# Transformer trunk of gated feed-forward, attention and state-space layers, 256 tokens

A Trainium2 kernel in Tile, and a series of changes to it. Each change is traced through the code, then its result is given.

The kernel keeps the hidden state `h` in SBUF and runs feed-forward, attention, feed-forward, feed-forward, state-space and feed-forward layers over it. Weights stream in as 1024-column units: `Weights` loads each into a `raw` slot, splits it into `hi` and `lo` parts, and hands the units out in packed order through `take` and `free`. TensorE sums high and low products in PSUM banks drawn from the tags `mm` and `sb`, with `tp` for transposes and smaller products, while VectorE and ScalarE evacuate and apply activations and GpSimd helps to normalise. Smaller jobs, such as `norm_job`, `attend`, `ssd` and `gate`, are generators that `tick` interleaves with the matmuls and `need` forces to finish. Tracked tile dependencies and slot waits order the engines.

## The kernel

This version passes the check below.

~~~python
from contextlib import ExitStack, nullcontext
import concourse.bass as bass
import concourse.tile as tile
from concourse import mybir
from concourse.masks import make_identity
from concourse._compat import with_exitstack
F32 = mybir.dt.float32
F32R = mybir.dt.float32r
AF = mybir.ActivationFunctionType
ALU = mybir.AluOpType
AX = mybir.AxisListType
P = 128
S = 256
D = 1024
KT = D // P
DFF = 2816
NFT = DFF // P
HD = 64
EPS = 1e-6
BIG = 1.0e30
NB = 8
RAW = 4
PF = 4
TAIL = 4
L_N0, L_N1, L_NX = 6.5, 3.0, 16.5
HIGH = 300
WARM = 6
CONV = 0
L_HEAD, L_FG, L_SM, L_PT = 7.0, 20.0, 5.0, 2.5
L_DT, L_GATE, L_S0, L_S1, L_S2, L_S3, L_SD = 18.0, 7.0, 2.0, 6.0, 1.0, 2.0, 6.0
WIN = 3
C_FL = 0
C_DT = C_FL + KT * 32
C_CW = C_DT + KT * 32
C_CB = C_CW + 24 * 4
C_QA = C_CB + 24
C_KA = C_QA + 1
C_QF = C_KA + 1
C_KF = C_QF + 1
C_FB = C_KF + 1
C_DB = C_FB + 1
C_AL = C_DB + 1
NSM = C_AL + 1
HK = NFT - 2
DOWN = [(c, k) for k0, k1 in ((0, HK), (HK, NFT)) for c in range(2) for k in range(k0, k1)]
START = [(b, k) for k in range(KT - 2) for b in range(4)]
START += [(b, k) for b in range(4) for k in range(KT - 2, KT)]
DOWN += [(c, k) for c in range(2, KT) for k in range(NFT)]
class Weights:
    def __init__(self, nc, raw, hl, src):
        self.nc, self.raw, self.hl, self.src = nc, raw, hl, src
        self.n = src.shape[0]
        self.loaded = self.split = self.next = self.freed = 0
        self.raws, self.parts = {}, {}
    def load(self, upto):
        while self.loaded < min(upto, self.n):
            t = self.raw.tile([P, 1024], F32, tag="raw", name="raw")
            if self.loaded:
                self.nc.sync.dma_start(t, self.src[self.loaded])
            self.raws[self.loaded] = t
            self.loaded += 1
    def convert(self):
        u = self.split
        self.load(u + RAW)
        w = self.raws.pop(u)
        hi = self.hl.tile([P, 1024], F32R, tag="hi", name="hi")
        lo = self.hl.tile([P, 1024], F32R, tag="lo", name="lo")
        self.split += 1
        self.parts[u] = (hi, lo)
        n = 1024 if u > 1 else 512 if u else 256
        for c in range(0, 1024, n):
            if c == 512:
                yield
            cs = slice(c, c + n)
            self.nc.scalar.copy(hi[:, cs], w[:, cs])
            self.nc.vector.tensor_tensor(lo[:, cs], w[:, cs], hi[:, cs].bitcast(F32), ALU.subtract)
        yield
    def ahead(self, upto):
        upto = min(upto, self.freed + NB, self.n)
        while self.split < upto:
            for _ in self.convert():
                pass
    def take(self):
        u = self.next
        self.next += 1
        self.ahead(u + 1 + PF)
        assert u < self.split
        return self.parts.pop(u)
    def free(self, n=1):
        self.freed += n
@with_exitstack
def tile_trunk(ctx, tc, x, wp, sm, gains, ssm_norm, sinks, dskip, out):
    nc = tc.nc
    V, A, G, T = nc.vector, nc.scalar, nc.gpsimd, nc.tensor
    cp = ctx.enter_context(tc.tile_pool(name="cp", bufs=1))
    raw = ctx.enter_context(tc.tile_pool(name="rawp", bufs=RAW))
    hl = ctx.enter_context(tc.tile_pool(name="hlp", bufs=NB))
    st = ctx.enter_context(tc.tile_pool(name="stp", bufs=4))
    ps = ctx.enter_context(tc.tile_pool(name="psp", bufs=4, space=bass.MemoryType.PSUM))
    pt = ctx.enter_context(tc.tile_pool(name="ptp", bufs=2, space=bass.MemoryType.PSUM))
    pb_ = ctx.enter_context(tc.tile_pool(name="pbp", bufs=2, space=bass.MemoryType.PSUM))
    dr = ctx.enter_context(tc.tile_pool(name="drp", bufs=1, space=bass.MemoryType.DRAM))
    def bank():
        return ps.tile([P, 512], F32, tag="mm", name="mm")
    def sbank():
        return pb_.tile([P, 512], F32, tag="sb", name="sb")
    def tbank():
        return pt.tile([P, 512], F32, tag="tp", name="tp")
    h = cp.tile([P, KT, S], F32, name="h")
    gn = cp.tile([P, 6 * KT], F32, name="gn")
    smt = cp.tile([P, NSM], F32, name="smt")
    W = Weights(nc, raw, hl, wp)
    nc.scalar.dma_start(gn, gains)
    W.load(1)
    for c0, c1 in ((0, 256), (256, 1024)):
        nc.sync.dma_start(W.raws[0][:, c0:c1], wp[0, :, c0:c1])
    for k0, k1 in ((0, 1), (1, 2), (2, 4), (4, 6), (6, 8)):
        nc.scalar.dma_start(h[:, k0:k1, :], x[:, k0:k1, :])
    W.load(RAW)
    idle = cp.tile([P, P], F32, name="idle")
    V.memset(idle, 0.0)
    warm = tbank()
    for _ in range(WARM):
        T.matmul(warm[:, 0:P], idle, idle, start=True, stop=True)
    ident = cp.tile([P, P], F32, name="ident")
    make_identity(nc, ident)
    mhalf = cp.tile([P, 8], F32, name="mhalf")
    V.memset(mhalf, -0.5)
    one2 = cp.tile([P, 2], F32, name="one2")
    V.memset(one2, 1.0)
    A.activation(one2, one2, AF.Copy)
    xhl = cp.tile([P, KT, 2, S], F32R, name="xhl")
    xh, xl = xhl[:, :, 0, :], xhl[:, :, 1, :]
    bg, due, deps = [], {}, {}
    now = [0.0]
    def step(g):
        try:
            due[g] = now[0] + (next(g) or 0.0)
        except StopIteration:
            if g in bg:
                bg.remove(g)
    def post(*gens, delay=0.0, after=()):
        for g in gens:
            due[g] = now[0] + delay
            deps[g] = after
            bg.append(g)
    def tick(dt):
        now[0] += dt
        ready = [g for g in bg if not any(d in bg for d in deps[g])]
        for g in ready[:WIN]:
            if due[g] <= now[0]:
                step(g)
    def need(*gens):
        for g in gens:
            if g in bg:
                need(*deps[g])
            while g in bg:
                step(g)
    def split_evac(dh, dl, src):
        i = A.copy(dh, src)
        V.tensor_tensor(dl, src, dh.bitcast(F32), ALU.subtract)
        return i
    def rstd_of(ssq, n, add=None):
        r = st.tile([P, n], F32, tag="rstd", name="rstd")
        if add is None:
            G.tensor_scalar(r, ssq, EPS, None, ALU.add)
        else:
            G.tensor_scalar(r, ssq, add, EPS, ALU.add, ALU.add)
        G.tensor_tensor(r, r, mhalf[:, 0:n], ALU.pow)
        return r
    sqa = cp.tile([P, S], F32, name="sqa")
    rn = {}
    def refresh(k, norm, sq=True):
        g = gn[:, norm * KT + k : norm * KT + k + 1]
        i = A.activation(xh[:, k, :], h[:, k, :], AF.Copy, scale=g)
        V.scalar_tensor_tensor(xl[:, k, :], h[:, k, :], g, xh[:, k, :].bitcast(F32),
                               ALU.mult, ALU.subtract)
        if sq:
            squares(k)
        return i
    def squares(k):
        q = cp.tile([P, S], F32, tag="sq", name="sqb", bufs=3) if k else sqa
        A.activation(q, h[:, k, :], AF.Square, scale=1.0 / 32.0)
        if k:
            G.tensor_tensor(sqa, sqa, q, ALU.add)
    def norm_job(high=HIGH):
        b = tbank()
        for t in range(2):
            for e in range(2):
                c = t * P + e * 64
                T.matmul(b[e * 64 : e * 64 + 64, 2 * t : 2 * t + 2], sqa[:, c : c + 64], one2,
                         start=True, stop=True)
        with tc.high_priority(offset=high) if high else nullcontext():
            r = st.tile([P, 2], F32, tag="rn", name="rn")
            V.tensor_scalar(r, b[:, 0:4:2], EPS, None, ALU.add)
            G.tensor_tensor(r, r, mhalf[:, 0:2], ALU.pow)
        yield L_N1
        b = tbank()
        for t in range(2):
            T.matmul(b[:, t * P : (t + 1) * P], r[:, t : t + 1].broadcast_to([P, P]), ident,
                     start=True, stop=True)
        with tc.high_priority(offset=high) if high else nullcontext():
            rB = cp.tile([P, S], F32, tag="rB", name="rB", bufs=2)
            A.copy(rB, b[:, 0:S])
        rn[0], rn[1] = r, rB
        yield
    def post_norm(delay=L_N0, high=HIGH):
        j = norm_job(high)
        post(j, delay=delay)
        return j
    def rb2():
        return rn[1][:, None, :].broadcast_to([P, 2, S])
    def pairs(acc):
        return acc.rearrange("p (k c) -> p k c", k=2)
    def mm_a(acc, sh, sl_, wh, wl, start, stop):
        T.matmul(acc, sh, wh, start=start, stop=False)
        T.matmul(acc, sh, wl, start=False, stop=False)
        T.matmul(acc, sl_, wh, start=False, stop=stop)
    def mm_b(acc, wh, wl, mh, ml, start, stop):
        T.matmul(acc, wh, mh, start=start, stop=False)
        T.matmul(acc, wh, ml, start=False, stop=False)
        T.matmul(acc, wl, mh, start=False, stop=stop)
    def chunk(nk=2, nu=4):
        accs = [bank(), bank()]
        n = 1024 // nk
        for j in range(nu):
            wh, wl = W.take()
            for t in range(2):
                ts_ = slice(t * P, (t + 1) * P)
                for i in range(nk):
                    k = j * nk + i
                    ws = slice(i * n, (i + 1) * n)
                    mm_a(accs[t][:, 0:n], xh[:, k, ts_], xl[:, k, ts_], wh[:, ws], wl[:, ws],
                         k == 0, k == KT - 1)
                tick(1.3)
            W.free()
        return accs
    def pair_t(first=False):
        acc = bank()
        us = [None, None]
        runs = [(0, 0, 6), (1, 0, 6), (0, 6, 8), (1, 6, 8)] if first else [(0, 0, 8), (1, 0, 8)]
        for q, k0, k1 in runs:
            if us[q] is None:
                us[q] = W.take()
            wh, wl = us[q]
            for k in range(k0, k1):
                ks = slice(k * P, (k + 1) * P)
                mm_b(acc[:, q * S : (q + 1) * S], wh[:, ks], wl[:, ks], xh[:, k, :], xl[:, k, :],
                     (q, k) == (0, 0), (q, k) == (1, KT - 1))
                if k % 2:
                    tick(0.65)
            if k1 == KT:
                W.free()
        return acc
    def proj_out(order, hi_of, lo_of, norm, before=None):
        accs = [bank() for _ in range(4)]
        n = len(order)
        def mm(u, i, b):
            k = order[i]
            for e in range(2):
                c = slice((2 * b + e) * P, (2 * b + e + 1) * P)
                mm_b(accs[b][:, e * S : (e + 1) * S], u[0][:, c], u[1][:, c], hi_of(k), lo_of(k),
                     i == 0 and e == 0, i == n - 1 and e == 1)
            tick(0.65)
        for i in range(n - TAIL):
            if before is not None:
                before(i)
            u = W.take()
            for b in range(4):
                mm(u, i, b)
            W.free()
        if before is not None:
            for i in range(n - TAIL, n):
                before(i)
        us = [W.take() for _ in range(TAIL)]
        for b in range(4):
            for q, i in enumerate(range(n - TAIL, n)):
                mm(us[q], i, b)
                if b == 3:
                    W.free()
            with tc.high_priority(offset=HIGH):
                hv = h[:, 2 * b : 2 * b + 2, :].rearrange("p k c -> p (k c)")
                V.tensor_tensor(hv, accs[b], hv, ALU.add)
                refresh(2 * b, norm)
                refresh(2 * b + 1, norm)
        return post_norm()
    def run(u, blocks):
        def cut(j):
            return slice(j * P, (j + 1) * P)
        for acc, j, m, first, _ in blocks:
            T.matmul(acc, u[0][:, cut(j)], m.rearrange("p e c -> p (e c)"), start=first, stop=False)
            tick(0.23)
        for acc, j, m, _, last in blocks:
            T.matmul(acc[:, 0:S], u[1][:, cut(j)], m[:, 0, :], start=False, stop=last)
            tick(0.12)
    def column(acc):
        run(W.take(), [(acc, k, xhl[:, k], k == 0, k == KT - 1) for k in range(KT)])
        W.free()
    def ffn(nj, norm, ready=3):
        with tc.tile_pool(name="ffp", bufs=1, reuse_waits="tile") as fp:
            ht = fp.tile([P, NFT, 2, S], F32R, name="ht")
            def total(acc, tag):
                b_ = fp.tile([P, S], F32, tag="lo" + tag, name="lo" + tag, bufs=2)
                A.copy(b_, acc[:, S : 2 * S])
                t_ = fp.tile([P, S], F32, tag="sum" + tag, name="sum" + tag, bufs=4)
                V.tensor_tensor(t_, acc[:, 0:S], b_, ALU.add)
                return t_
            def gate(s_):
                V.tensor_tensor(s_, s_, rn[1], ALU.mult)
                A.activation(s_, s_, AF.Silu)
                V.tensor_tensor(s_, s_, rn[1], ALU.mult)
            def up(f, t_, s_):
                V.tensor_tensor(t_, t_, s_, ALU.mult)
                split_evac(ht[:, f, 0, :], ht[:, f, 1, :], t_)
            accs = [sbank(), sbank(), bank(), bank()]
            for n in range(0, len(START), 4):
                if n % 8 == 0:
                    u = W.take()
                run(u, [(accs[b], (n + j) % 8, xhl[:, k], k == 0, k == KT - 1)
                        for j, (b, k) in enumerate(START[n : n + 4])])
                if n % 8 == 4:
                    W.free()
                for b, k in START[n : n + 4]:
                    if k == KT - 1:
                        accs[b] = total(accs[b], "gu"[b % 2])
            late = [(0, accs[0], accs[1]), (1, accs[2], accs[3])]
            def finish():
                q, a, b = late.pop(0)
                gate(a)
                up(q, b, a)
            for f in range(2, NFT):
                g_, u_ = bank(), bank()
                column(g_)
                if f == ready:
                    need(nj)
                if f >= ready and late:
                    finish()
                s_ = total(g_, "g")
                ahead = not late
                if ahead:
                    gate(s_)
                column(u_)
                t_ = total(u_, "u")
                if ahead:
                    up(f, t_, s_)
                else:
                    late.append((f, s_, t_))
                    if f >= ready:
                        finish()
                if f == 10 and norm == 1:
                    nc.sync.dma_start(smt, sm)
            accs, blocks = {}, []
            for n, (d, k) in enumerate(DOWN):
                if n % 8 == 0:
                    u = W.take()
                if k == 0:
                    accs[d] = bank()
                blocks.append((accs[d], n % 8, ht[:, k], k == 0, k == NFT - 1))
                if n % 8 == 7 or k == NFT - 1:
                    run(u, blocks)
                    blocks = []
                if n % 8 == 7:
                    W.free()
                if k == NFT - 1:
                    with tc.high_priority(offset=HIGH):
                        for e in range(2):
                            V.scalar_tensor_tensor(h[:, d, :], accs[d][:, e * S : (e + 1) * S], 0.5,
                                                   h[:, d, :], ALU.mult, ALU.add)
                        if norm is None:
                            nc.sync.dma_start(out[:, d, :], h[:, d, :])
                        else:
                            refresh(d, norm)
            return None if norm is None else post_norm()
    def split_small(pool, c0, n, tag, bufs):
        a = pool.tile([P, 2, n], F32R, tag=tag, name="wsm", bufs=bufs)
        A.copy(a[:, 0, :], smt[:, c0 : c0 + n])
        V.tensor_tensor(a[:, 1, :], smt[:, c0 : c0 + n], a[:, 0, :].bitcast(F32), ALU.subtract)
        return a[:, 0, :], a[:, 1, :]
    def small_proj(w2):
        acc = bank()
        o = acc[0:32, 0:S]
        wh, wl = w2
        for k in range(KT):
            ksl = slice(k * 32, (k + 1) * 32)
            T.matmul(o, wh[:, ksl], xh[:, k, :], start=(k == 0), stop=False)
            T.matmul(o, wh[:, ksl], xl[:, k, :], start=False, stop=False)
            T.matmul(o, wl[:, ksl], xh[:, k, :], start=False, stop=(k == KT - 1))
        return o
    def log1p_exp(q, xb):
        l, e, u = q
        A.activation(e, xb, AF.Abs)
        i = A.activation(e, e, AF.Exp, scale=-1.0)
        V.tensor_scalar(u, e, 1.0, None, ALU.add)
        A.activation(l, u, AF.Ln)
        V.scalar_tensor_tensor(e, u, 1.0, e, ALU.subtract, ALU.subtract)
        V.reciprocal(u, u)
        V.tensor_tensor(e, e, u, ALU.mult)
        V.tensor_tensor(l, l, e, ALU.subtract)
        return i
    def attention(nj, norm):
        with ExitStack() as es:
            ap = es.enter_context(tc.tile_pool(name="atp", bufs=1, reuse_waits="tile"))
            kfT = ap.tile([P, 4, S], F32, name="kfT")
            qfT = ap.tile([P, 4, S], F32, name="qfT")
            qaT = ap.tile([P, 4, S], F32, name="qaT")
            kaT = ap.tile([P, 2, S], F32, name="kaT")
            vf = ap.tile([P, 2, 512], F32, name="vf")
            va = ap.tile([P, 2, P], F32, name="va")
            oh = ap.tile([P, 8, S], F32R, name="oh")
            ol = ap.tile([P, 8, S], F32R, name="ol")
            fbc = ap.tile([P, 8, S], F32, name="fbc")
            nb0 = ap.tile([P, 8, P], F32, name="nb0")
            fq = ap.tile([P, 2, 32], F32, name="fq")
            snk = ap.tile([P, 8], F32, name="snk")
            msk = ap.tile([P, 2, P], F32, name="msk")
            wfl = split_small(ap, C_FL, KT * 32, "wfl", 1)
            nc.sync.dma_start(snk, sinks.partition_broadcast(P))
            V.memset(msk, 0.0)
            G.affine_select(out=msk[:, 0, :], in_=msk[:, 0, :], pattern=[[1, P]],
                            compare_op=ALU.is_ge, fill=BIG, base=-1, channel_multiplier=-1)
            G.affine_select(out=msk[:, 1, :], in_=msk[:, 1, :], pattern=[[-1, P]],
                            compare_op=ALU.is_ge, fill=BIG, base=0, channel_multiplier=1)
            def head_norm(acc, nh, dst, gcol, t, dup=1):
                w = nh * HD
                sq = ap.tile([P, 512], F32, tag="sq", name="sq", bufs=2)
                A.activation(sq[:, 0:w], acc[:, 0:w], AF.Square, scale=rs8[:, t : t + 1])
                ssq = st.tile([P, 8], F32, tag="hss", name="hss")
                V.tensor_reduce(ssq[:, 0:nh], sq[:, 0:w].rearrange("p (n d) -> p n d", n=nh),
                                AX.X, ALU.add)
                r = rstd_of(ssq[:, 0:nh], nh)
                G.tensor_scalar(r, r, rn[0][:, t : t + 1], None, ALU.mult)
                av = acc[:, 0:w].rearrange("p (n d) -> p n d", n=nh)
                hv = ap.tile([P, 512], F32, tag="hv", name="hv", bufs=2)
                for q in range(dup):
                    o_ = hv[:, 0 : w * dup].rearrange("p (n q d) -> p n q d", n=nh, q=dup)[:, :, q, :]
                    V.tensor_tensor(o_, av, r[:, :, None].broadcast_to([P, nh, HD]), ALU.mult)
                yield L_HEAD
                b = tbank()
                nt = w * dup // P
                for k in range(nt):
                    T.transpose(b[:, k * P : (k + 1) * P], hv[:, k * P : (k + 1) * P], ident)
                A.activation(dst[:, 0:nt, t * P : (t + 1) * P],
                             b[:, 0 : nt * P].rearrange("p (k c) -> p k c", k=nt),
                             AF.Copy, scale=smt[:, gcol : gcol + 1])
                yield
            def forget(acc):
                q = ap.tile([32, 4, S], F32, name="fq4")
                xb, l, lf, one = (q[:, i, :] for i in range(4))
                V.tensor_tensor(xb, acc, rn[1][0:32, :], ALU.mult)
                V.tensor_scalar(xb, xb, smt[0:32, C_FB : C_FB + 1], None, ALU.add)
                log1p_exp((l, lf, one), xb)
                V.scalar_tensor_tensor(lf, xb, 0.0, l, ALU.min, ALU.subtract)
                G.memset(one, 1.0)
                cum = xb
                V.tensor_tensor_scan(cum, one, lf, 0.0, ALU.mult, ALU.add)
                scr = dr.tile([8, S], F32, name="scr_f")
                nc.sync.dma_start(scr, cum[0:8, :])
                nc.sync.dma_start(fbc, scr[None, :, :].partition_broadcast(P))
                yield L_FG
                b = tbank()
                for t in range(2):
                    T.transpose(b[:, t * 32 : (t + 1) * 32], cum[:, t * P : (t + 1) * P],
                                ident[0:32, 0:32])
                V.tensor_copy(fq, b[:, 0:64].rearrange("p (t c) -> p t c", t=2))
                yield
                for dst, src in ((nb0, fbc[:, :, 0:P]), (fbc[:, :, P:S], fbc[:, :, P:S])):
                    G.affine_select(out=dst, in_=src, pattern=[[0, 8], [-1, P]],
                                    compare_op=ALU.is_ge, fill=BIG, base=0, channel_multiplier=1)
                yield
            def attend(fox, t, pairs):
                K = P * (t + 1)
                npr = len(pairs)
                qT = qfT if fox else qaT
                sc = [sbank(), sbank()]
                for q, j in enumerate(pairs):
                    for e in range(2):
                        rs = slice(e * HD, e * HD + HD)
                        kT_ = kfT[rs, j, 0:K] if fox else kaT[rs, j // 2, 0:K]
                        T.matmul(sc[e][:, q * K : (q + 1) * K], qT[rs, j, t * P : (t + 1) * P],
                                 kT_, start=True, stop=True)
                nh = 2 * npr
                pb = ap.tile([P, 2, 512], F32, tag="pb", name="pb", bufs=2)
                mx = st.tile([P, 2, 4], F32, tag="mx", name="mx")
                den = st.tile([P, 2, 4], F32, tag="den", name="den")
                for e in range(2):
                    sv = sc[e][:, 0 : npr * K].rearrange("p (n k) -> p n k", n=npr)
                    pv = pb[:, e, 0 : npr * K].rearrange("p (n k) -> p n k", n=npr)
                    if fox:
                        h0 = 2 * pairs[0] + e
                        nb = (fbc if t else nb0)[:, h0 : h0 + 2 * npr - 1 : 2, :]
                    else:
                        nb = msk.rearrange("p a b -> p (a b)")[:, None, S - K : S].broadcast_to([P, npr, K])
                    V.scalar_tensor_tensor(pv, sv, 0.125, nb, ALU.mult, ALU.subtract)
                for e in range(2):
                    pv = pb[:, e, 0 : npr * K].rearrange("p (n k) -> p n k", n=npr)
                    V.tensor_reduce(mx[:, e, 0:npr], pv, AX.X, ALU.max)
                if not fox:
                    h0 = 2 * pairs[0]
                    sk = snk[:, h0 : h0 + nh].rearrange("p (n e) -> p e n", e=2)
                    V.tensor_tensor(mx[:, :, 0:npr], mx[:, :, 0:npr], sk, ALU.max)
                nm = st.tile([P, 2, 4], F32, tag="nm", name="nm")
                if fox:
                    h0 = 2 * pairs[0]
                    fv = fq[:, t, h0 : h0 + nh].rearrange("p (n e) -> p e n", e=2)
                    V.tensor_tensor(mx[:, :, 0:npr], mx[:, :, 0:npr], fv, ALU.add)
                    V.tensor_tensor(nm[:, :, 0:npr], fv, mx[:, :, 0:npr], ALU.subtract)
                else:
                    V.tensor_scalar(nm[:, :, 0:npr], mx[:, :, 0:npr], -1.0, None, ALU.mult)
                for e in range(2):
                    for q in range(npr):
                        pq = pb[:, e, q * K : (q + 1) * K]
                        A.activation(pq, pq, AF.Exp, bias=nm[:, e, q : q + 1],
                                     accum_out=den[:, e, q : q + 1])
                if not fox:
                    es_ = st.tile([P, 2, 4], F32, tag="es", name="es")
                    V.tensor_tensor(es_[:, :, 0:npr], sk, mx[:, :, 0:npr], ALU.subtract)
                    A.activation(es_[:, :, 0:npr], es_[:, :, 0:npr], AF.Exp)
                    V.tensor_tensor(den[:, :, 0:npr], den[:, :, 0:npr], es_[:, :, 0:npr], ALU.add)
                rd = st.tile([P, 2, 4], F32, tag="rd", name="rd")
                V.reciprocal(rd[:, :, 0:npr], den[:, :, 0:npr])
                pv = pb[:, :, 0 : npr * K].rearrange("p e (n k) -> p e n k", n=npr)
                V.tensor_tensor(pv, pv, rd[:, :, 0:npr, None].broadcast_to([P, 2, npr, K]), ALU.mult)
                yield L_SM
                pT = ap.tile([P, 2, 512], F32, tag="pT", name="pT", bufs=2)
                for e in range(2):
                    b = tbank()
                    for k in range(npr * K // P):
                        T.transpose(b[:, k * P : (k + 1) * P], pb[:, e, k * P : (k + 1) * P], ident)
                    if e:
                        A.copy(pT[:, e, 0 : npr * K], b[:, 0 : npr * K])
                    else:
                        V.tensor_copy(pT[:, e, 0 : npr * K], b[:, 0 : npr * K])
                yield L_PT
                o = sbank()
                nk = K // P
                for q, j in enumerate(pairs):
                    for k in range(nk):
                        for e in range(2):
                            if fox:
                                c = (2 * j + e) * HD
                                v_ = vf[:, k, c : c + HD]
                            else:
                                v_ = va[:, k, (j // 2) * HD : (j // 2 + 1) * HD]
                            T.matmul(o[e * HD : (e + 1) * HD, q * P : (q + 1) * P], v_,
                                     pT[:, e, (q * nk + k) * P : (q * nk + k + 1) * P],
                                     start=(k == 0), stop=(k == nk - 1))
                kt0 = (4 if fox else 0) + pairs[0]
                split_evac(oh[:, kt0 : kt0 + npr, t * P : (t + 1) * P],
                           ol[:, kt0 : kt0 + npr, t * P : (t + 1) * P],
                           o[:, 0 : npr * P].rearrange("p (k c) -> p k c", k=npr))
                yield
            aqa = chunk()
            need(nj)
            rs8 = st.tile([P, 2], F32, tag="rs8", name="rs8")
            G.tensor_scalar(rs8, rn[0], 0.125, None, ALU.mult)
            qa_j = [head_norm(aqa[t], 8, qaT, C_QA, t) for t in range(2)]
            post(*qa_j)
            fg_j = forget(small_proj(wfl))
            post(fg_j)
            tick(2.6)
            aka = chunk(4, 2)
            for t in range(2):
                A.activation(va[:, t, :], aka[t][:, P : 2 * P], AF.Copy, scale=rn[0][:, t : t + 1])
            ka_j = [head_norm(aka[t], 2, kaT, C_KA, t, dup=2) for t in range(2)]
            post(*ka_j)
            swa = [attend(False, 0, [0, 1, 2, 3]), attend(False, 1, [0, 1]),
                   attend(False, 1, [2, 3])]
            akf = chunk()
            kf_j = [head_norm(akf[t], 8, kfT, C_KF, t) for t in range(2)]
            post(*kf_j)
            for j in kf_j:
                step(j)
            post(*swa, after=qa_j + ka_j)
            aqf = chunk()
            qf_j = [head_norm(aqf[t], 8, qfT, C_QF, t) for t in range(2)]
            post(*qf_j)
            for j in qf_j:
                step(j)
            avf = chunk()
            for t in range(2):
                A.activation(vf[:, t, :], avf[t], AF.Copy, scale=rn[0][:, t : t + 1])
            fd = qf_j + kf_j + [fg_j]
            fox = [attend(True, 0, [0, 1, 2, 3]), attend(True, 1, [0, 1]),
                   attend(True, 1, [2, 3])]
            need(*swa)
            post(*fox, after=fd)
            def before(i):
                if i >= 4:
                    need(*fox)
            return proj_out(list(range(8)), lambda k: oh[:, k, :], lambda k: ol[:, k, :],
                            norm, before)
    def ssm(nj, norm):
        with ExitStack() as es:
            sp = es.enter_context(tc.tile_pool(name="ssp", bufs=1, reuse_waits="tile"))
            CT = sp.tile([P, 4, S], F32, name="CT")
            BT = sp.tile([P, 4, S], F32, name="BT")
            yhl = {}
            db = sp.tile([P, 32], F32, name="db")
            dtn = sp.tile([P, 2, 32], F32, name="dtn")
            acn = sp.tile([P, 2, 32], F32, name="acn")
            nac = sp.tile([P, 2, 32], F32, name="nac")
            eac = sp.tile([P, 32], F32, name="eac")
            scr = dr.tile([32, S], F32, name="scr_a")
            wdt = split_small(sp, C_DT, KT * 32, "yb", 8)
            nc.sync.dma_start(db, dskip.partition_broadcast(P))
            def dts(acc):
                q = sp.tile([32, 4, S], F32, tag="yb", name="dq4", bufs=8)
                xb, l, ad, one = (q[:, i, :] for i in range(4))
                V.tensor_tensor(xb, acc, rn[1][0:32, :], ALU.mult)
                V.tensor_scalar(xb, xb, smt[0:32, C_DB : C_DB + 1], None, ALU.add)
                first = log1p_exp((l, ad, one), xb)
                V.scalar_tensor_tensor(xb, xb, 0.0, l, ALU.max, ALU.add)
                dT, ac = xb, l
                ea = sp.tile([32, 1], F32, name="ea")
                with tc.issue_after(first.ins):
                    A.activation(ea, smt[0:32, C_AL : C_AL + 1], AF.Exp)
                V.tensor_scalar(ad, dT, ea, -1.0, ALU.mult, ALU.mult)
                G.memset(one, 1.0)
                for c in range(2):
                    cs = slice(c * P, (c + 1) * P)
                    V.tensor_tensor_scan(ac[:, cs], one[:, cs], ad[:, cs], 0.0, ALU.mult, ALU.add)
                nc.sync.dma_start(scr, ac)
                yield L_DT
                b = tbank()
                i32 = ident[0:32, 0:32]
                for t in range(2):
                    T.transpose(b[:, t * 32 : (t + 1) * 32], dT[:, t * P : (t + 1) * P], i32)
                    T.transpose(b[:, 64 + t * 32 : 96 + t * 32], ac[:, t * P : (t + 1) * P], i32)
                V.tensor_copy(dtn, b[:, 0:64].rearrange("p (t c) -> p t c", t=2))
                V.tensor_copy(acn, b[:, 64:128].rearrange("p (t c) -> p t c", t=2))
                V.tensor_scalar(nac, acn, -1.0, None, ALU.mult)
                yield
            def conv2(acc, cts, dsts):
                xr = sp.tile([P, 512], F32, tag="cvx", name="cvx", bufs=2)
                V.tensor_tensor(pairs(xr), pairs(acc), rb2(), ALU.mult)
                for q in range(2):
                    ct, dst = cts[q], dsts[q]
                    a_ = xr[:, q * S : (q + 1) * S]
                    o_ = sp.tile([P, S], F32, tag="cv", name="cv", bufs=2)
                    cw = smt[:, C_CW + ct * 4 : C_CW + ct * 4 + 4]
                    A.activation(o_, a_, AF.Identity, scale=cw[:, 3:4],
                                 bias=smt[:, C_CB + ct : C_CB + ct + 1])
                    for d_ in range(1, 4):
                        V.scalar_tensor_tensor(o_[:, d_:S], a_[:, 0 : S - d_], cw[:, 3 - d_ : 4 - d_],
                                               o_[:, d_:S], ALU.mult, ALU.add)
                    A.activation(dst, o_, AF.Silu)
            y1, ngs = {}, {}
            def ssd(g, xT):
                hs = slice(g * 8, g * 8 + 8)
                sg = sp.tile([P, 2, 8, P], F32, tag="seg", name="seg", bufs=1)
                for c in range(2):
                    nc.sync.dma_start(sg[:, c], scr[None, hs, c * P : (c + 1) * P].partition_broadcast(P))
                for c in range(2):
                    G.affine_select(out=sg[:, c], in_=sg[:, c], pattern=[[0, 8], [1, P]],
                                    compare_op=ALU.is_ge, fill=-BIG, base=0, channel_multiplier=-1)
                b = tbank()
                for c in range(2):
                    cs = slice(c * P, (c + 1) * P)
                    T.matmul(b[:, cs], BT[:, g, cs], CT[:, g, cs], start=True, stop=True)
                T.transpose(b[:, 256:384], BT[:, g, 0:P], ident)
                cb = sp.tile([P, 2, P], F32, tag="cb", name="cb", bufs=2)
                A.copy(cb, b[:, 0:S].rearrange("p (c l) -> p c l", c=2))
                bn = sp.tile([P, P], F32, tag="bn", name="bn", bufs=2)
                A.copy(bn, b[:, 256:384])
                yield L_S0
                yt = sp.tile([P, 2, 8, HD], F32, tag="yb", name="y1", bufs=8)
                xd = []
                for c in range(2):
                    b = tbank()
                    for k in range(4):
                        T.transpose(b[:, k * P : (k + 1) * P], xT[:, k, c * P : (c + 1) * P], ident)
                    bv = b.rearrange("p (n d) -> p n d", n=8)
                    A.copy(yt[:, c], bv)
                    xd_ = sp.tile([P, 8, HD], F32, tag="xd", name="xd", bufs=2)
                    V.tensor_tensor(xd_, bv, dtn[:, c, hs, None].broadcast_to([P, 8, HD]), ALU.mult)
                    G.tensor_tensor(yt[:, c], yt[:, c], db[:, hs, None].broadcast_to([P, 8, HD]), ALU.mult)
                    xd.append(xd_)
                    yield
                i = None
                for c in (1, 0):
                    for q in range(8):
                        with tc.issue_after(i.ins) if i is not None else nullcontext():
                            i = A.activation(sg[:, c, q, :], sg[:, c, q, :], AF.Exp,
                                             bias=nac[:, c, g * 8 + q : g * 8 + q + 1])
                if g == 0:
                    with tc.issue_after(i.ins):
                        A.activation(eac, acn[:, 1, :], AF.Exp)
                xe = sp.tile([P, 8, HD], F32, tag="xe", name="xe", bufs=2)
                V.tensor_tensor(xe, xd[0], sg[:, 0, :, P - 1 : P].broadcast_to([P, 8, HD]), ALU.mult)
                for c in range(2):
                    V.tensor_tensor(sg[:, c], sg[:, c], cb[:, c : c + 1, :].broadcast_to([P, 8, P]), ALU.mult)
                    yield L_S1 + L_S2 * c
                bs = sbank()
                T.matmul(bs, bn, xe.rearrange("p n d -> p (n d)"), start=True, stop=True)
                sta = sp.tile([P, 512], F32, tag="sta", name="sta", bufs=1)
                A.copy(sta, bs)
                yield L_S3
                for c in range(2):
                    b = sbank()
                    for q in range(8):
                        for e in range(2):
                            es_ = slice(e * 64, e * 64 + 64)
                            T.matmul(b[es_, q * HD : (q + 1) * HD], sg[:, c, q, es_], xd[c][:, q, :],
                                     start=True, stop=True)
                    V.tensor_tensor(yt[:, c], yt[:, c], b.rearrange("p (n d) -> p n d", n=8), ALU.add)
                    yield
                b = sbank()
                T.matmul(b, CT[:, g, P:S], sta, start=True, stop=True)
                tmp = sp.tile([P, 8, HD], F32, tag="xe", name="tmp", bufs=2)
                V.tensor_tensor(tmp, b.rearrange("p (n d) -> p n d", n=8),
                                eac[:, hs, None].broadcast_to([P, 8, HD]), ALU.mult)
                V.tensor_tensor(yt[:, 1], yt[:, 1], tmp, ALU.add)
                y1[g] = yt
                yield
            def gate(g, t, sz):
                if t == 0:
                    yhl[g] = (sp.tile([P, 4, S], F32R, tag="yb", name="yh", bufs=8),
                              sp.tile([P, 4, S], F32R, tag="yb", name="yl", bufs=8))
                    ngs[g] = sp.tile([P, 512], F32, tag="ng", name="ng", bufs=1)
                    nc.sync.dma_start(ngs[g], ssm_norm[:, g * 512 : (g + 1) * 512].partition_broadcast(P))
                yh, yl = yhl[g]
                y = y1[g][:, t].rearrange("p n d -> p (n d)")
                V.tensor_tensor(y, y, sz, ALU.mult)
                ssq = st.tile([P, 1], F32, tag="gss", name="gss")
                A.activation(sz, y, AF.Square, scale=512.0 ** -0.5, accum_out=ssq)
                r = rstd_of(ssq, 1)
                V.scalar_tensor_tensor(sz, y, r, ngs[g], ALU.mult, ALU.mult)
                yield L_GATE
                b = tbank()
                for k in range(4):
                    T.transpose(b[:, k * P : (k + 1) * P], sz[:, k * P : (k + 1) * P], ident)
                ts_ = slice(t * P, (t + 1) * P)
                split_evac(yh[:, :, ts_], yl[:, :, ts_],
                           b.rearrange("p (k c) -> p k c", k=4))
                yield
            def silu_z(accs):
                r = []
                for t in range(2):
                    s_ = sp.tile([P, 512], F32, tag="sz", name="sz", bufs=4)
                    A.activation(s_, accs[t], AF.Silu, scale=rn[0][:, t : t + 1])
                    r.append(s_)
                return r
            jobs, gates = [], []
            def pair(cts, dsts):
                conv2(pair_t(), cts, dsts)
            for g in range(4):
                if g > 1:
                    need(jobs[g - 2])
                xT = sp.tile([P, 4, S], F32, tag="xsT", name="xsT", bufs=2)
                bc = (16 + g, 20 + g), (BT[:, g, :], CT[:, g, :])
                if g == 0:
                    a0 = pair_t(True)
                    aj = small_proj(wdt)
                    tick(2.6)
                    a1 = pair_t()
                    need(nj)
                    conv2(a0, *bc)
                    jd = dts(aj)
                    post(jd)
                    conv2(a1, (0, 1), (xT[:, 0, :], xT[:, 1, :]))
                else:
                    pair(*bc)
                for q in range(2 if g == 0 else 0, 4, 2):
                    pair((g * 4 + q, g * 4 + q + 1), (xT[:, q, :], xT[:, q + 1, :]))
                jobs.append(ssd(g, xT))
                post(jobs[g], delay=L_SD, after=[jd] + jobs[:g])
                az = chunk()
                if g > 1:
                    need(*gates[g - 2])
                sz = silu_z(az)
                gates.append([gate(g, t, sz[t]) for t in range(2)])
                post(*gates[g], after=[jobs[g]])
            def before(i):
                if i % 4 == 0:
                    need(*gates[i // 4])
            return proj_out(list(range(16)), lambda k: yhl[k // 4][0][:, k % 4, :],
                            lambda k: yhl[k // 4][1][:, k % 4, :], norm, before)
    for k in range(KT):
        last = refresh(k, 0, False)
        if k % 2 == 0:
            first = W.convert()
        next(first, None)
    W.ahead(RAW + 1)
    with tc.issue_after(last.ins):
        for k in range(KT):
            squares(k)
    nj = post_norm(L_NX, 0)
    nj = ffn(nj, 1, 4)
    nj = attention(nj, 2)
    nj = ffn(nj, 3)
    nj = ffn(nj, 4)
    nj = ssm(nj, 5)
    ffn(nj, None)
    assert W.next == W.n, (W.next, W.n)
def _pack(i):
    import numpy as np
    units = []
    def cols(w, c0, n):
        a = w[:, c0 : c0 + n].reshape(KT, P, n).transpose(1, 0, 2).reshape(P, KT * n)
        for j in range(KT * n // 1024):
            units.append(a[:, j * 1024 : (j + 1) * 1024])
    def rows(w, order):
        for k in order:
            units.append(w[k * P : (k + 1) * P, :])
    def ffn(nm, l):
        g, u, d = i[nm + "_w_gate"][l], i[nm + "_w_up"][l], i[nm + "_w_down"][l]
        a = np.stack([(g, u)[b % 2][k * P : (k + 1) * P, b // 2 * P : (b // 2 + 1) * P] for b, k in START], 1)
        for j in range(0, len(START), 8):
            units.append(a[:, j : j + 8].reshape(P, 1024))
        for f in range(2, NFT):
            for w in (g, u):
                cols(w, f * P, P)
        a = np.stack([d[k * P : (k + 1) * P, c * P : (c + 1) * P] for c, k in DOWN], 1)
        for j in range(0, len(DOWN), 8):
            units.append(a[:, j : j + 8].reshape(P, 1024))
    ffn("ffn1", 0)
    w = i["attn_w_in"][0]
    cols(w, 0, 512)
    cols(w, 512, 256)
    cols(w, 1280, 512)
    cols(w, 768, 512)
    cols(w, 1792, 512)
    rows(i["attn_w_out"][0], range(8))
    ffn("ffn2", 0)
    ffn("ffn1", 1)
    w = i["ssm_w_in"][0]
    for g in range(4):
        for c in (4096 + g * P, 4608 + g * P):
            cols(w, c, P)
        for c in range(4):
            cols(w, 2048 + g * 512 + c * P, P)
        cols(w, g * 512, 512)
    rows(i["ssm_w_out"][0], range(16))
    ffn("ffn2", 1)
    wp = np.ascontiguousarray(np.stack(units))
    sm = np.zeros((P, NSM), np.float32)
    def padded(w, n, c):
        a = np.zeros((KT, P, 32), np.float32)
        a[:, :, 0:n] = w.reshape(KT, P, n)
        sm[:, c : c + KT * 32] = a.transpose(1, 0, 2).reshape(P, KT * 32)
    padded(i["attn_w_in"][0][:, 2304:2312], 8, C_FL)
    padded(i["ssm_w_in"][0][:, 5120:5152], 32, C_DT)
    sm[:, C_CW : C_CW + 96] = i["ssm_conv_w"][0].T.reshape(24, P, 4).transpose(1, 0, 2).reshape(P, 96)
    sm[:, C_CB : C_CB + 24] = i["ssm_conv_b"][0].reshape(24, P).T
    for nm, c in (("swa_q_norm", C_QA), ("swa_k_norm", C_KA), ("fox_q_norm", C_QF), ("fox_k_norm", C_KF)):
        sm[:, c] = np.concatenate([i[nm][0], i[nm][0]])
    sm[0:8, C_FB] = i["attn_forget_bias"][0]
    sm[0:32, C_DB] = i["ssm_dt_bias"][0]
    sm[0:32, C_AL] = i["ssm_a_log"][0]
    gains = np.stack([i["ffn1_norm"][0], i["mix_norm"][0], i["ffn2_norm"][0],
                      i["ffn1_norm"][1], i["mix_norm"][1], i["ffn2_norm"][1]])
    return {
        "x": np.ascontiguousarray(i["x"][0].T.reshape(KT, P, S).transpose(1, 0, 2)),
        "wp": wp,
        "sm": sm,
        "gains": np.ascontiguousarray(gains.reshape(6, KT, P).transpose(2, 0, 1).reshape(P, 6 * KT)),
        "ssm_norm": np.ascontiguousarray(i["ssm_norm"]),
        "sinks": np.ascontiguousarray(i["swa_sinks"]),
        "dskip": np.ascontiguousarray(i["ssm_d_skip"]),
    }
def kernel(**inputs):
    import numpy as _np
    import concourse.bacc as _bacc
    import concourse.tile as _tile
    from concourse import mybir as _mybir
    from concourse.bass_utils import run_bass_kernel_spmd as _run
    packed = _pack({k: _np.asarray(v) for k, v in inputs.items()})
    nc = _bacc.Bacc("TRN2", target_bir_lowering=False, num_devices=1)
    arrays, args = {}, []
    for name, a in packed.items():
        arrays[f"in_{name}_dram"] = a
        args.append(nc.dram_tensor(f"in_{name}_dram", a.shape, _mybir.dt.from_np(a.dtype), kind="ExternalInput").ap())
    args.append(nc.dram_tensor("out_0_dram", (P, KT, S), _mybir.dt.float32, kind="ExternalOutput").ap())
    with _tile.TileContext(nc) as tc:
        tile_trunk(tc, *args)
    r = _run(nc, [arrays], core_ids=[0])
    o = r.results[0]["out_0_dram"]
    return _np.ascontiguousarray(o.transpose(2, 1, 0)).reshape(1, S, D)
~~~

## The check

Each version is built for the chip and then run in the instruction-level simulator with its race detector on. The run must end, and the outputs must be finite and agree with the reference within bounds. A version can fail by a data race (a PSUM bank conflict among them), a semaphore race, a deadlock, NaN or inf, wrong values, a read of memory that it has not written, or a refusal by the build. The simulator fills memory that was never written with NaN and refuses most reads of bytes that still belong to an earlier tile. Tile gives a tile its slot at its first write; tiles of one tag take their slots in the order in which the code first writes them, while other ready work may be reordered; a deadlock over slots is found when the kernel is built.

## Change 1, to the kernel above

~~~diff
--- before.py
+++ after.py
@@ -199,7 +199,7 @@
         for t in range(2):
             T.matmul(b[:, t * P : (t + 1) * P], r[:, t : t + 1].broadcast_to([P, P]), ident,
                      start=True, stop=True)
-        with tc.high_priority(offset=high) if high else nullcontext():
+        with tc.high_priority(offset=HIGH):
             rB = cp.tile([P, S], F32, tag="rB", name="rB", bufs=2)
             A.copy(rB, b[:, 0:S])
         rn[0], rn[1] = r, rB
~~~

The copy of the broadcast norm factor into `rB` in `norm_job` now always runs at the raised priority `HIGH`, also for the first norm, which passes `high=0`. Two things are to be checked: whether the raised `A.copy` still follows the matmuls that fill its `tbank()` tile, and whether the `rB` and `tp` slots are still handed over in code order without a circular wait.

`A.copy(rB, b[:, 0:S])` reads 256 columns of `b`. The two matmuls with `r[:, t : t + 1].broadcast_to([P, P])` write columns 0 to 127 and 128 to 255, and both stand before the copy in the code. The copy therefore carries a tracked read-after-write dependency on each. Priority chooses only among instructions whose dependencies are met, so the raised copy can overtake other ready ScalarE work but not these matmuls.

`rB` has two slots, and the first norm's tile is the first of its tag, so its write waits for no reader. The third `rB` tile waits for the first one's readers, the `gate` multiplies by `rn[1]` in the first `ffn`, which are all earlier code.

`tp` also has two slots. `warm` holds one until its six matmuls, which read only `idle`, are done. The column sums of `sqa` hold the other until `V.tensor_scalar` has read them. The broadcast tile needs one of these back, and neither release waits for `rB`. The copy then releases the broadcast tile itself.

Verdict: it passes the check.

Result: the version passed the check.

## Change 2, to the kernel above

~~~diff
--- before.py
+++ after.py
@@ -27,7 +27,7 @@
 WARM = 6
 CONV = 0
 L_HEAD, L_FG, L_SM, L_PT = 7.0, 20.0, 5.0, 2.5
-L_DT, L_GATE, L_S0, L_S1, L_S2, L_S3, L_SD = 18.0, 7.0, 2.0, 6.0, 1.0, 2.0, 6.0
+L_DT, L_GATE, L_S0, L_S1, L_S2, L_S3, L_SD, L_RT = 18.0, 7.0, 2.0, 6.0, 1.0, 2.0, 6.0, 2.0
 WIN = 3
 C_FL = 0
 C_DT = C_FL + KT * 32
@@ -645,24 +645,32 @@
                                                o_[:, d_:S], ALU.mult, ALU.add)
                     A.activation(dst, o_, AF.Silu)
             y1, ngs = {}, {}
+            sgs, skip, squared = {}, {}, {}
+            def seg(g):
+                sg = sgs[g] = sp.tile([P, 2, 8, P], F32, tag="seg", name="seg", bufs=2)
+                for c in range(2):
+                    nc.sync.dma_start(sg[:, c], scr[None, g * 8 : g * 8 + 8, c * P : (c + 1) * P]
+                                      .partition_broadcast(P))
+                return sg
             def ssd(g, xT):
                 hs = slice(g * 8, g * 8 + 8)
-                sg = sp.tile([P, 2, 8, P], F32, tag="seg", name="seg", bufs=1)
+                sg = seg(g) if g == 0 else sgs[g]
                 for c in range(2):
-                    nc.sync.dma_start(sg[:, c], scr[None, hs, c * P : (c + 1) * P].partition_broadcast(P))
-                for c in range(2):
-                    G.affine_select(out=sg[:, c], in_=sg[:, c], pattern=[[0, 8], [1, P]],
-                                    compare_op=ALU.is_ge, fill=-BIG, base=0, channel_multiplier=-1)
+                    with tc.issue_after(skip[g - 1].ins) if g else nullcontext():
+                        G.affine_select(out=sg[:, c], in_=sg[:, c], pattern=[[0, 8], [1, P]],
+                                        compare_op=ALU.is_ge, fill=-BIG, base=0, channel_multiplier=-1)
                 b = tbank()
                 for c in range(2):
                     cs = slice(c * P, (c + 1) * P)
                     T.matmul(b[:, cs], BT[:, g, cs], CT[:, g, cs], start=True, stop=True)
                 T.transpose(b[:, 256:384], BT[:, g, 0:P], ident)
-                cb = sp.tile([P, 2, P], F32, tag="cb", name="cb", bufs=2)
+                cb = sp.tile([P, 2, P], F32, tag="cb", name="cb", bufs=1)
                 A.copy(cb, b[:, 0:S].rearrange("p (c l) -> p c l", c=2))
-                bn = sp.tile([P, P], F32, tag="bn", name="bn", bufs=2)
+                bn = sp.tile([P, P], F32, tag="bn", name="bn", bufs=1)
                 A.copy(bn, b[:, 256:384])
                 yield L_S0
+                if g < 3:
+                    seg(g + 1)
                 yt = sp.tile([P, 2, 8, HD], F32, tag="yb", name="y1", bufs=8)
                 xd = []
                 for c in range(2):
@@ -673,7 +681,8 @@
                     A.copy(yt[:, c], bv)
                     xd_ = sp.tile([P, 8, HD], F32, tag="xd", name="xd", bufs=2)
                     V.tensor_tensor(xd_, bv, dtn[:, c, hs, None].broadcast_to([P, 8, HD]), ALU.mult)
-                    G.tensor_tensor(yt[:, c], yt[:, c], db[:, hs, None].broadcast_to([P, 8, HD]), ALU.mult)
+                    skip[g] = G.tensor_tensor(yt[:, c], yt[:, c], db[:, hs, None].broadcast_to([P, 8, HD]),
+                                              ALU.mult)
                     xd.append(xd_)
                     yield
                 i = None
@@ -704,7 +713,7 @@
                                      start=True, stop=True)
                     V.tensor_tensor(yt[:, c], yt[:, c], b.rearrange("p (n d) -> p n d", n=8), ALU.add)
                     yield
-                b = sbank()
+                b = bank()
                 T.matmul(b, CT[:, g, P:S], sta, start=True, stop=True)
                 tmp = sp.tile([P, 8, HD], F32, tag="xe", name="tmp", bufs=2)
                 V.tensor_tensor(tmp, b.rearrange("p (n d) -> p n d", n=8),
@@ -722,10 +731,11 @@
                 y = y1[g][:, t].rearrange("p n d -> p (n d)")
                 V.tensor_tensor(y, y, sz, ALU.mult)
                 ssq = st.tile([P, 1], F32, tag="gss", name="gss")
-                A.activation(sz, y, AF.Square, scale=512.0 ** -0.5, accum_out=ssq)
+                squared[g, t] = A.activation(sz, y, AF.Square, scale=512.0 ** -0.5, accum_out=ssq)
                 r = rstd_of(ssq, 1)
+                yield L_RT
                 V.scalar_tensor_tensor(sz, y, r, ngs[g], ALU.mult, ALU.mult)
-                yield L_GATE
+                yield L_GATE - L_RT
                 b = tbank()
                 for k in range(4):
                     T.transpose(b[:, k * P : (k + 1) * P], sz[:, k * P : (k + 1) * P], ident)
~~~

The `seg` tile gets two slots and is loaded one group ahead, `cb` and `bn` drop to one, `ssd`'s last product moves from `sbank()` to `bank()`, and `gate` gains a yield. Two things are to be checked: whether `ssd`'s `bank()` tile always gets an `mm` slot without waiting on `proj_out`'s `accs`, and whether each prefetched `seg` tile is written only after its slot's earlier readers.

`psp` has four `mm` slots, and `proj_out` takes `accs = [bank() for _ in range(4)]`. Each is first written at `i = 0` and read only after its last blocks, `i` = 12 to 15. `ssd(3, xT)` is posted before the last `chunk()`, and its delays up to `T.matmul(b, CT[:, g, P:S], sta, start=True, stop=True)` add to 6 + 2 + 6 + 7 + 2 = 23. `chunk()` ticks 8 × 1.3 = 10.4, and three ticks of 0.65 precede the fourth accumulator's first matmul: 12.35. The calls `need(*gates[g - 2])` and `need(*gates[0])` do not step this job.

So four accumulators hold all `mm` slots when group 3's `bank()` tile asks for a fifth. An accumulator is released only after matmuls that read `yhl[3]`. `gate` writes `yhl[3]` from `y1[3]`, which needs `tmp`, which reads the waiting bank. The circle is closed.

`seg(2)` is called in `ssd(1)`, which starts after `jobs[0]` has left `bg`. Its DMA waits for that slot's emitted readers, and `seg(3)` likewise for group 1's. That place holds.

Verdict: it deadlocks.

Result: the version deadlocked.

~~~text
DeadlockException: Deadlock detected!
Tile mm_9065 (needed by I-9066, InstMatmult from kernel.py::717) is waiting for a slot of tag 'mm' (without tag= or offset=, a tile's tag is its name) of pool 'psp' (bufs=4); all of that tag's slots are held by mm_8714, mm_8715, mm_8716, mm_8717.
Tile hi_9383 (needed by I-9385, InstTensorCopy from kernel.py::75) is waiting for a slot of tag 'hi' (without tag= or offset=, a tile's tag is its name) of pool 'hlp' (bufs=8); all of that tag's slots are held by hi_9055, hi_9106, hi_9138, hi_9168, hi_9212, hi_9218, hi_9224, hi_9230.
Tile raw_9403 (needed by I-9404, InstDMACopy from kernel.py::59) is waiting for a slot of tag 'raw' (without tag= or offset=, a tile's tag is its name) of pool 'rawp' (bufs=4); all of that tag's slots are held by raw_9216, raw_9222, raw_9228, raw_9381.
[cut]
~~~

## Change 3, to the kernel above

~~~diff
--- before.py
+++ after.py
@@ -284,17 +284,15 @@
                 refresh(2 * b, norm)
                 refresh(2 * b + 1, norm)
         return post_norm()
-    def run(u, blocks):
-        def cut(j):
-            return slice(j * P, (j + 1) * P)
-        for acc, j, m, first, _ in blocks:
-            T.matmul(acc, u[0][:, cut(j)], m.rearrange("p e c -> p (e c)"), start=first, stop=False)
-            tick(0.23)
-        for acc, j, m, _, last in blocks:
-            T.matmul(acc[:, 0:S], u[1][:, cut(j)], m[:, 0, :], start=False, stop=last)
-            tick(0.12)
+    def piece(acc, wh, wl, mhl, start, stop):
+        T.matmul(acc, wh, mhl.rearrange("p e c -> p (e c)"), start=start, stop=False)
+        T.matmul(acc[:, 0:S], wl, mhl[:, 0, :], start=False, stop=stop)
+        tick(0.35)
     def column(acc):
-        run(W.take(), [(acc, k, xhl[:, k], k == 0, k == KT - 1) for k in range(KT)])
+        wh, wl = W.take()
+        for k in range(KT):
+            ks = slice(k * P, (k + 1) * P)
+            piece(acc, wh[:, ks], wl[:, ks], xhl[:, k], k == 0, k == KT - 1)
         W.free()
     def ffn(nj, norm, ready=3):
         with tc.tile_pool(name="ffp", bufs=1, reuse_waits="tile") as fp:
@@ -313,16 +311,16 @@
                 V.tensor_tensor(t_, t_, s_, ALU.mult)
                 split_evac(ht[:, f, 0, :], ht[:, f, 1, :], t_)
             accs = [sbank(), sbank(), bank(), bank()]
-            for n in range(0, len(START), 4):
-                if n % 8 == 0:
-                    u = W.take()
-                run(u, [(accs[b], (n + j) % 8, xhl[:, k], k == 0, k == KT - 1)
-                        for j, (b, k) in enumerate(START[n : n + 4])])
-                if n % 8 == 4:
+            us = [W.take()]
+            for n, (b, k) in enumerate(START):
+                if n and n % 8 == 0:
+                    us.append(W.take())
+                ks = slice(n % 8 * P, (n % 8 + 1) * P)
+                piece(accs[b], us[-1][0][:, ks], us[-1][1][:, ks], xhl[:, k], k == 0, k == KT - 1)
+                if n % 8 == 7:
                     W.free()
-                for b, k in START[n : n + 4]:
-                    if k == KT - 1:
-                        accs[b] = total(accs[b], "gu"[b % 2])
+                if k == KT - 1:
+                    accs[b] = total(accs[b], "gu"[b % 2])
             late = [(0, accs[0], accs[1]), (1, accs[2], accs[3])]
             def finish():
                 q, a, b = late.pop(0)
@@ -349,16 +347,14 @@
                         finish()
                 if f == 10 and norm == 1:
                     nc.sync.dma_start(smt, sm)
-            accs, blocks = {}, []
+            accs, u = {}, None
             for n, (d, k) in enumerate(DOWN):
                 if n % 8 == 0:
                     u = W.take()
                 if k == 0:
                     accs[d] = bank()
-                blocks.append((accs[d], n % 8, ht[:, k], k == 0, k == NFT - 1))
-                if n % 8 == 7 or k == NFT - 1:
-                    run(u, blocks)
-                    blocks = []
+                ks = slice(n % 8 * P, (n % 8 + 1) * P)
+                piece(accs[d], u[0][:, ks], u[1][:, ks], ht[:, k], k == 0, k == NFT - 1)
                 if n % 8 == 7:
                     W.free()
                 if k == NFT - 1:
@@ -775,17 +771,18 @@
                     need(*gates[i // 4])
             return proj_out(list(range(16)), lambda k: yhl[k // 4][0][:, k % 4, :],
                             lambda k: yhl[k // 4][1][:, k % 4, :], norm, before)
+    warm = tbank()
+    for _ in range(WARM):
+        T.matmul(warm[:, 0:P], ident, ident, start=True, stop=True)
     for k in range(KT):
         last = refresh(k, 0, False)
-        if k % 2 == 0:
-            first = W.convert()
-        next(first, None)
-    W.ahead(RAW + 1)
+        if k in (1, 5, 7):
+            W.ahead((1, 5, 7).index(k) + 1)
     with tc.issue_after(last.ins):
         for k in range(KT):
             squares(k)
-    nj = post_norm(L_NX, 0)
-    nj = ffn(nj, 1, 4)
+    nj = post_norm()
+    nj = ffn(nj, 1)
     nj = attention(nj, 2)
     nj = ffn(nj, 3)
     nj = ffn(nj, 4)
@@ -804,10 +801,7 @@
             units.append(w[k * P : (k + 1) * P, :])
     def ffn(nm, l):
         g, u, d = i[nm + "_w_gate"][l], i[nm + "_w_up"][l], i[nm + "_w_down"][l]
-        a = np.stack([(g, u)[b % 2][k * P : (k + 1) * P, b // 2 * P : (b // 2 + 1) * P] for b, k in START], 1)
-        for j in range(0, len(START), 8):
-            units.append(a[:, j : j + 8].reshape(P, 1024))
-        for f in range(2, NFT):
+        for f in range(NFT):
             for w in (g, u):
                 cols(w, f * P, P)
         a = np.stack([d[k * P : (k + 1) * P, c * P : (c + 1) * P] for c, k in DOWN], 1)
~~~

The batched `run` becomes a per-block `piece`, the start-up conversions, warm-up and first norm's timing change, and `_pack` lays out every gate and up column through `cols`. Two things are to be checked: whether the blocks `_pack` writes match the `(b, k)` order in which `ffn` walks `START`, and whether the first `norm_job` reads `sqa` only after all `squares`.

After the change `_pack` calls `cols(w, f * P, P)` for every `f`, so the first four units are gate tile 0, up tile 0, gate tile 1 and up tile 1. Slot `j` of each unit holds row tile `j`. `ffn` still walks `START`, whose 32 entries begin (0,0), (1,0), (2,0), (3,0), (0,1), and takes slot `n % 8` of unit `n // 8`.

At `n = 1` the pair (1,0) needs up tile 0, rows 0 to 127. Slot 1 of unit 0 holds gate tile 0, rows 128 to 255, and this is multiplied with `xhl[:, 0]` into `accs[1]`. Only `n` = 0, 30 and 31 meet their own block. Both layouts fill four units, so no shape and no count at `W.next == W.n` differs. Hidden tiles 0 and 1 of all four feed-forward layers are summed from wrong weights.

The eight `squares` calls are emitted before `post_norm()` makes the job, and the job's matmuls read `sqa`, so they wait for the last add. `need(nj)` at `f == 3` precedes every use of `rn[1]`. That place holds, and the output is finite but wrong.

Verdict: it gives wrong values.

Result: the version gave wrong values.

~~~text
output 0 (1, 256, 1024): relative error 8.563e-01 (under 2e-2 is asked for); farthest at (0, 200, 511): 33.67241287231445 for -22.884443283081055
~~~

## Change 4, to the kernel above

~~~diff
--- before.py
+++ after.py
@@ -284,17 +284,15 @@
                 refresh(2 * b, norm)
                 refresh(2 * b + 1, norm)
         return post_norm()
-    def run(u, blocks):
-        def cut(j):
-            return slice(j * P, (j + 1) * P)
-        for acc, j, m, first, _ in blocks:
-            T.matmul(acc, u[0][:, cut(j)], m.rearrange("p e c -> p (e c)"), start=first, stop=False)
-            tick(0.23)
-        for acc, j, m, _, last in blocks:
-            T.matmul(acc[:, 0:S], u[1][:, cut(j)], m[:, 0, :], start=False, stop=last)
-            tick(0.12)
+    def piece(acc, wh, wl, mhl, start, stop):
+        T.matmul(acc, wh, mhl.rearrange("p e c -> p (e c)"), start=start, stop=False)
+        T.matmul(acc[:, 0:S], wl, mhl[:, 0, :], start=False, stop=stop)
+        tick(0.35)
     def column(acc):
-        run(W.take(), [(acc, k, xhl[:, k], k == 0, k == KT - 1) for k in range(KT)])
+        wh, wl = W.take()
+        for k in range(KT):
+            ks = slice(k * P, (k + 1) * P)
+            piece(acc, wh[:, ks], wl[:, ks], xhl[:, k], k == 0, k == KT - 1)
         W.free()
     def ffn(nj, norm, ready=3):
         with tc.tile_pool(name="ffp", bufs=1, reuse_waits="tile") as fp:
@@ -313,16 +311,16 @@
                 V.tensor_tensor(t_, t_, s_, ALU.mult)
                 split_evac(ht[:, f, 0, :], ht[:, f, 1, :], t_)
             accs = [sbank(), sbank(), bank(), bank()]
-            for n in range(0, len(START), 4):
-                if n % 8 == 0:
-                    u = W.take()
-                run(u, [(accs[b], (n + j) % 8, xhl[:, k], k == 0, k == KT - 1)
-                        for j, (b, k) in enumerate(START[n : n + 4])])
-                if n % 8 == 4:
+            us = [W.take()]
+            for n, (b, k) in enumerate(START):
+                if n and n % 8 == 0:
+                    us.append(W.take())
+                ks = slice(n % 8 * P, (n % 8 + 1) * P)
+                piece(accs[b], us[-1][0][:, ks], us[-1][1][:, ks], xhl[:, k], k == 0, k == KT - 1)
+                if n % 8 == 7:
                     W.free()
-                for b, k in START[n : n + 4]:
-                    if k == KT - 1:
-                        accs[b] = total(accs[b], "gu"[b % 2])
+                if k == KT - 1:
+                    accs[b] = total(accs[b], "gu"[b % 2])
             late = [(0, accs[0], accs[1]), (1, accs[2], accs[3])]
             def finish():
                 q, a, b = late.pop(0)
@@ -349,16 +347,14 @@
                         finish()
                 if f == 10 and norm == 1:
                     nc.sync.dma_start(smt, sm)
-            accs, blocks = {}, []
+            accs, u = {}, None
             for n, (d, k) in enumerate(DOWN):
                 if n % 8 == 0:
                     u = W.take()
                 if k == 0:
                     accs[d] = bank()
-                blocks.append((accs[d], n % 8, ht[:, k], k == 0, k == NFT - 1))
-                if n % 8 == 7 or k == NFT - 1:
-                    run(u, blocks)
-                    blocks = []
+                ks = slice(n % 8 * P, (n % 8 + 1) * P)
+                piece(accs[d], u[0][:, ks], u[1][:, ks], ht[:, k], k == 0, k == NFT - 1)
                 if n % 8 == 7:
                     W.free()
                 if k == NFT - 1:
~~~

The batched `run`, which issued all high-part matmuls before the low-part ones, is replaced by `piece`, which issues both for one block at a time. Two things are to be checked: whether every accumulator in the `START` and `DOWN` loops keeps one opening `start` and complete sums before it is read, and whether each block still uses its own slice of a unit not yet passed to `W.free`.

Each accumulator is one `[P, 512]` fp32 bank: two `sb` and two `mm` for `START`, one `mm` per `d` for `DOWN`. `piece` passes `start` only to the high matmul, true at `k == 0`, so each bank is opened once. The Trainium skill's PSUM page says such a start clears the bits of its own 2 KiB bank, and later matmuls add where bits are set. The opening matmul covers all 512 columns, so the low matmul that follows adds onto columns 0 to 255.

In `START`, `total` is called after both matmuls of `k == 7`: 8 high and 8 low products. In `DOWN`, tiles 0 and 1 interleave in separate banks, and `h` is updated after `k == NFT - 1`: 22 high and 22 low products.

A unit is taken at `n % 8 == 0`, `ks` selects slice `n % 8`, and `W.free()` follows both matmuls of block 7. That gives 32 / 8 = 4 and 176 / 8 = 22 whole units. `column` frees after its eight slices. At `take` of unit `u`, `freed` is `u`, so conversion reaches `u + 5`, within eight slots.

Verdict: it passes the check.

Result: the version passed the check.

## Change 5, on top of change 4

~~~diff
--- before.py
+++ after.py
@@ -190,7 +190,7 @@
                 c = t * P + e * 64
                 T.matmul(b[e * 64 : e * 64 + 64, 2 * t : 2 * t + 2], sqa[:, c : c + 64], one2,
                          start=True, stop=True)
-        with tc.high_priority(offset=high) if high else nullcontext():
+        with tc.high_priority(offset=HIGH):
             r = st.tile([P, 2], F32, tag="rn", name="rn")
             V.tensor_scalar(r, b[:, 0:4:2], EPS, None, ALU.add)
             G.tensor_tensor(r, r, mhalf[:, 0:2], ALU.pow)
@@ -199,7 +199,7 @@
         for t in range(2):
             T.matmul(b[:, t * P : (t + 1) * P], r[:, t : t + 1].broadcast_to([P, P]), ident,
                      start=True, stop=True)
-        with tc.high_priority(offset=high) if high else nullcontext():
+        with tc.high_priority(offset=HIGH):
             rB = cp.tile([P, S], F32, tag="rB", name="rB", bufs=2)
             A.copy(rB, b[:, 0:S])
         rn[0], rn[1] = r, rB
~~~

Both priority blocks in `norm_job` now always use `HIGH`, so the `high` argument, zero for the first norm, no longer has any effect. Two things are to be checked: whether the raised writes of `r` and `rB` still follow the matmuls and `squares` they depend on, and whether the `rn`, `rB` and `tp` slots still pass between tiles without a circular wait.

`squares(0)` writes `sqa`, and `squares(1)` to `squares(7)` add into it, all emitted before `post_norm(L_NX, 0)` creates the job. The job's four matmuls read `sqa`, and `V.tensor_scalar` reads columns 0 and 2 of the `b` they fill. `G.tensor_tensor` then finishes `r`, two matmuls broadcast it, and `A.copy` reads their 256 columns. Every link is a tracked read-after-write dependency. Priority picks among ready instructions only, so neither raised block can pass its producers.

`rn` has four slots for six norms, and the first norm's tile finds a free one. The fifth waits for the first tile's readers, the two broadcast matmuls. The sixth waits for the second's, which are all in `attention` or its norm job. `rB` has two slots, and its third tile waits for the `gate` multiplies of the first `ffn`.

In `tp`, `warm` is released by six matmuls that read only `idle`, and the sums tile by `V.tensor_scalar`. The broadcast tile needs one of those two slots and neither release reads `rB`. Every wait points back to earlier code.

Verdict: it passes the check.

Result: the version passed the check.

## Change 6, to the kernel above

~~~diff
--- before.py
+++ after.py
@@ -27,7 +27,7 @@
 WARM = 6
 CONV = 0
 L_HEAD, L_FG, L_SM, L_PT = 7.0, 20.0, 5.0, 2.5
-L_DT, L_GATE, L_S0, L_S1, L_S2, L_S3, L_SD = 18.0, 7.0, 2.0, 6.0, 1.0, 2.0, 6.0
+L_DT, L_GATE, L_S0, L_S1, L_S2, L_S3, L_SD, L_RT = 18.0, 7.0, 2.0, 6.0, 1.0, 2.0, 6.0, 2.0
 WIN = 3
 C_FL = 0
 C_DT = C_FL + KT * 32
@@ -645,24 +645,32 @@
                                                o_[:, d_:S], ALU.mult, ALU.add)
                     A.activation(dst, o_, AF.Silu)
             y1, ngs = {}, {}
+            sgs, skip, squared = {}, {}, {}
+            def seg(g):
+                sg = sgs[g] = sp.tile([P, 2, 8, P], F32, tag="seg", name="seg", bufs=2)
+                for c in range(2):
+                    nc.sync.dma_start(sg[:, c], scr[None, g * 8 : g * 8 + 8, c * P : (c + 1) * P]
+                                      .partition_broadcast(P))
+                return sg
             def ssd(g, xT):
                 hs = slice(g * 8, g * 8 + 8)
-                sg = sp.tile([P, 2, 8, P], F32, tag="seg", name="seg", bufs=1)
+                sg = seg(g) if g == 0 else sgs[g]
                 for c in range(2):
-                    nc.sync.dma_start(sg[:, c], scr[None, hs, c * P : (c + 1) * P].partition_broadcast(P))
-                for c in range(2):
-                    G.affine_select(out=sg[:, c], in_=sg[:, c], pattern=[[0, 8], [1, P]],
-                                    compare_op=ALU.is_ge, fill=-BIG, base=0, channel_multiplier=-1)
+                    with tc.issue_after(skip[g - 1].ins) if g else nullcontext():
+                        G.affine_select(out=sg[:, c], in_=sg[:, c], pattern=[[0, 8], [1, P]],
+                                        compare_op=ALU.is_ge, fill=-BIG, base=0, channel_multiplier=-1)
                 b = tbank()
                 for c in range(2):
                     cs = slice(c * P, (c + 1) * P)
                     T.matmul(b[:, cs], BT[:, g, cs], CT[:, g, cs], start=True, stop=True)
                 T.transpose(b[:, 256:384], BT[:, g, 0:P], ident)
-                cb = sp.tile([P, 2, P], F32, tag="cb", name="cb", bufs=2)
+                cb = sp.tile([P, 2, P], F32, tag="cb", name="cb", bufs=1)
                 A.copy(cb, b[:, 0:S].rearrange("p (c l) -> p c l", c=2))
-                bn = sp.tile([P, P], F32, tag="bn", name="bn", bufs=2)
+                bn = sp.tile([P, P], F32, tag="bn", name="bn", bufs=1)
                 A.copy(bn, b[:, 256:384])
                 yield L_S0
+                if g < 3:
+                    seg(g + 1)
                 yt = sp.tile([P, 2, 8, HD], F32, tag="yb", name="y1", bufs=8)
                 xd = []
                 for c in range(2):
@@ -673,10 +681,11 @@
                     A.copy(yt[:, c], bv)
                     xd_ = sp.tile([P, 8, HD], F32, tag="xd", name="xd", bufs=2)
                     V.tensor_tensor(xd_, bv, dtn[:, c, hs, None].broadcast_to([P, 8, HD]), ALU.mult)
-                    G.tensor_tensor(yt[:, c], yt[:, c], db[:, hs, None].broadcast_to([P, 8, HD]), ALU.mult)
+                    skip[g] = G.tensor_tensor(yt[:, c], yt[:, c], db[:, hs, None].broadcast_to([P, 8, HD]),
+                                              ALU.mult)
                     xd.append(xd_)
                     yield
-                i = None
+                i = squared.get((g - 1, 1)) or squared.get((g - 1, 0))
                 for c in (1, 0):
                     for q in range(8):
                         with tc.issue_after(i.ins) if i is not None else nullcontext():
@@ -722,10 +731,11 @@
                 y = y1[g][:, t].rearrange("p n d -> p (n d)")
                 V.tensor_tensor(y, y, sz, ALU.mult)
                 ssq = st.tile([P, 1], F32, tag="gss", name="gss")
-                A.activation(sz, y, AF.Square, scale=512.0 ** -0.5, accum_out=ssq)
+                squared[g, t] = A.activation(sz, y, AF.Square, scale=512.0 ** -0.5, accum_out=ssq)
                 r = rstd_of(ssq, 1)
+                yield L_RT
                 V.scalar_tensor_tensor(sz, y, r, ngs[g], ALU.mult, ALU.mult)
-                yield L_GATE
+                yield L_GATE - L_RT
                 b = tbank()
                 for k in range(4):
                     T.transpose(b[:, k * P : (k + 1) * P], sz[:, k * P : (k + 1) * P], ident)
~~~

The `seg` tile gets two slots and a load one group ahead, `cb` and `bn` drop to one, `gate` gains a yield, and `ssd`'s exponentials are queued behind the previous group's `squared` instruction. Two things are to be checked: whether the enlarged `seg` ring fits SBUF and each slot is refilled only after its last reader, and whether the `issue_after` edges form no cycle with slot waits.

A `seg` tile is 2 × 8 × 128 × 4 = 8192 bytes per partition. A second slot adds 8192, and `cb` and `bn` give back 1024 and 512, so `ssp` needs about 94,750. `cp`, `rawp`, `hlp` and `stp` hold about 117,760. The sum, about 212,510, is under the about 208 KiB that the Trainium skill's SBUF page gives as usable. `seg(g + 1)` is called in `ssd(g)`, which starts only when `jobs[:g]` have left `bg`. The slot's earlier tile, of group `g - 1`, has all its readers emitted, and the DMA waits for them. The readers of group `g - 1`'s `cb` and `bn` are likewise emitted before group `g` writes its own.

`i` is a `Square` that `gate(g - 1, t)` has already emitted, or `None`, which gives `nullcontext()`. That `Square` reads `y1[g - 1]` and overwrites `sz`, and its `gss` slot comes back when `rstd_of` reads an older `ssq`; none needs group `g`'s exponentials. `skip[g - 1]` was emitted likewise.

The new yield keeps `r` alive between steps. `need(*gates[g - 2])` leaves at most two groups of gates, so four `r` tiles, and `rstd` has four slots. The next `ng` tile waits for both gates' reads of `ngs[g]`, which need no later tile. No wait closes a circle.

Verdict: it passes the check.

Result: the version passed the check.
